# A change to a kernel

A Trainium2 kernel in raw Bass. Each change is traced through the code before it is run; then its result is given, and at the end why.

## The inputs

From the reference program:

~~~python
D_MODEL = 1024
BATCH = 1
SEQ = 256
DEPTH = 1
N_META = 16
EPS = 1e-6
SB_HEADS = 8
SB_HEAD_DIM = D_MODEL // 16
SB_WIDTH = SB_HEADS * SB_HEAD_DIM
SB_BLOCK = 128
GLA_HEADS = 4
GLA_DV = D_MODEL // 8
GLA_DK = GLA_DV // 2
GLA_WIDTH = GLA_HEADS * GLA_DV
GLA_KW = GLA_HEADS * GLA_DK
GLA_GATE_RANK = 16
GLA_TAU = 16.0
GLA_CHUNK = 64
MIX_WIDTH = SB_WIDTH + GLA_WIDTH
IN_SPLITS = [SB_WIDTH, SB_WIDTH, SB_WIDTH, GLA_KW, GLA_KW, GLA_WIDTH, GLA_WIDTH, GLA_GATE_RANK]
IN_COLS = sum(IN_SPLITS)
PEER_HEADS = 8
PEER_NKEYS = 128
PEER_TOPK = 16
PEER_QDIM = 128
PEER_HALF = PEER_QDIM // 2
N_EXPERTS = PEER_NKEYS * PEER_NKEYS
PEER_BLOCK = 256
N_HEADS = 8
HEAD_DIM = 128
ATTN_WIDTH = N_HEADS * HEAD_DIM
N_IDX_HEADS = 8
IDX_DIM = 64
TOPK_MAX = 256
CONV_WIDTH = D_MODEL
CONV_K = 3
D_FF = ((8 * D_MODEL // 3 + 255) // 256) * 256
Q_BLOCK = 128
IDX_SCALE = (N_IDX_HEADS ** -0.5) * (IDX_DIM ** -0.5)
PROJ_WIDTH = int(sum(_PROJ_SIZES))
_drawn_inputs = setup_inputs
def setup_inputs(seed=0):
    out = dict(first_inputs(seed))
    for name, value in second_inputs(seed + 1).items():
        if name != "x":
            out[name + "_2"] = value
    return out
def setup_inputs(seed=0):
    import zlib
    import numpy as np
    out = dict(_drawn_inputs(seed))
    spreads = {}
    factors = {'norm_ffn_g_2': 4.068, 'norm_final_g_2': 2.824}
    for name, (base, spread) in spreads.items():
        noise = np.random.default_rng([zlib.crc32(name.encode()), seed]).standard_normal(out[name].shape)
        drawn = base * np.exp(spread * noise) if base else spread * noise
        out[name] = __import__('jax').numpy.asarray(drawn.astype(out[name].dtype))
    for name, factor in factors.items():
        out[name] = (out[name] * factor).astype(out[name].dtype)
    return out
~~~

## The kernel

This version passes the check below. Parts that the changes do not touch are left out, as marked.

~~~python
import math
from contextlib import ExitStack
import numpy as np
import concourse.bass as bass
from concourse import mybir
F32 = mybir.dt.float32
F32R = mybir.dt.float32r
BF16 = mybir.dt.bfloat16
U32 = mybir.dt.uint32
ALU = mybir.AluOpType
ACT = mybir.ActivationFunctionType
AX = mybir.AxisListType
P = 128
D = 1024
C = D // P
META = 16
REAL = 256
T = META + REAL
EPS = 1e-6
SB_HEADS, SB_DIM = 8, 64
GLA_HEADS, GLA_DK, GLA_DV = 4, 64, 128
# ... lines 22 to 29 left out
ROW = 2 * D
# ... lines 31 to 34 left out
IDX_HEADS, IDX_DIM = 8, 64
KEEP = min(256, T // 4)
IDX_SCALE = (IDX_HEADS ** -0.5) * (IDX_DIM ** -0.5)
CONV_K = 3
D_FF = ((8 * D // 3 + 255) // 256) * 256
# ... lines 40 to 42 left out
COLS = 128
# ... lines 44 to 51 left out
    first, at = {}, 0
    for name, n in counts:
        first[name] = at
        at += n
    return first, dict(counts), at
FIRST, COUNT, BLOCKS = stages()
SMALL = {}
_at = 0
for _name, _n in (("glr", C * GLA_RANK), ("gate_up", GLA_HEADS * GLA_DK), ("norm1", C), ("norm2", C),
                  ("norm_ffn", C), ("sb_norm", 4),
                  ("gla_norm", 4), ("b_gate", 2), ("conv", CONV_K * C)):
    SMALL[_name] = (_at, _n)
# ... lines 64 to 70 stand in the diff
                  ("w_in_2_values_0", 8), ("w_in_2_features", 44), ("w_in_2_values", 4),
                  ("w_in_2_gates", 16), ("w_conv_out_2", 8), ("w_attn_out_2", 8), ("w_out_2", 8), ("w_gate_up_2", 2 * FF)):
    TILE0[_name] = _at
    _at += _n
BANKS = 4
WORK = 30020
TILES = _at
EARLY_AT, EARLY_STEP = SLOTS // 2 + 42, 10
BANK = [g % 2 if g < TILE0["w_out"] or 0 <= g - TILE0["w_peer_q"] < 8 else g % 2 + 2 if 0 <= g - TILE0["w_in_2_values_0"] < 8
# ... lines 80 to 84 left out
VALUE_AT = [512, 768, 0, 256]
SKIP_2 = [META] * 4 + [META - CONV_K + 1] * 16 + [META] * 8 + [0] * 8 + [META] * 8
PAIR = 2 * META
OWN_FROM = 6
OWN = (0, 5, 10, 15, 20, 26, 32)
def build(nc, stream, rows_dram, small_dram, keys_dram, kiwi_dram, gain_dram, x_dram, gain_rows_dram, meta_2_dram, out_dram):
    with ExitStack() as ctx:
        def sb(name, shape, dt=F32):
            return ctx.enter_context(nc.sbuf_tensor(name, shape, dt))
        def sem(name):
            return ctx.enter_context(nc.semaphore(name))
        ps = ctx.enter_context(nc.psum_tensor("ps", [P, 8, 512], F32))
        work = sb("work", [P, WORK])
        ring = sb("ring", [P, RING, BLOCK])
        res = sb("res", [P, C, T])
        w_hi = sb("w_hi", [P, RING, BLOCK], F32R)
        w_lo = sb("w_lo", [P, RING, BLOCK], F32R)
        x_hi = sb("x_hi", [P, C * T], F32R)
        x_lo = sb("x_lo", [P, C * T], F32R)
        x_peer = sb("x_peer", [P, C * REAL], F32R)
        peer_root = sb("peer_root", [P, 2])
        keys_sb = sb("keys_sb", [P, KEYS_COLS])
        small = sb("small", [P, SMALL_COLS])
        norm1_gain = sb("norm1_gain", [P, C])
        ones = sb("ones", [P, P])
        eps = sb("eps", [P, 1])
        zeros = sb("zeros", [P, P])
        ident = sb("ident", [P, P])
# ... lines 113 to 119 stand in the diff
        spare = sb("spare", [P, 2 * T])
        var, rstd = spare[:, 0:T], spare[:, T:2 * T]
        def tokens_of(x, n):
            return x[:, 0:C * n].rearrange("p (c t) -> p c t", c=C)
        x_parts = {n: (tokens_of(x_hi, n), tokens_of(x_lo, n)) for n in (T, REAL)}
        def view(name):
            at, n = SMALL[name]
            return small[:, at:at + n]
        glr_w = view("glr").rearrange("p (c n) -> p c n", c=C)
# ... lines 129 to 140 left out
        one = carve([("feat", 16 * T), ("ones_t", T), ("vtok", 3 * D), ("kbd", 4 * P), ("vbd", 512),
# ... lines 142 to 147 left out
        at = one_at["mix"]
        for name, n in (("gx", 2 * T), ("dq", 2 * REAL), ("eqm", 2 * REAL), ("eqw", 2 * P), ("km", 2 * PAIR), ("kx", 2 * P)):
# ... lines 150 to 175 left out
        sqh, rh = one["ke"], one["qall"][:, 0:2 * D].rearrange("p (k n) -> p k n", k=2)
# ... lines 177 to 185 left out
        for name, n in (("qp", PH * REAL), ("sc", CHAINS * 2 * NKEYS), ("v", 2 * TOPK), ("cand", SPREAD),
# ... lines 187 to 190 left out
                        ("diag", DIAGS * P), ("product", 2 * D), ("scaled", D), ("normed", D), ("stats", 24)):
# ... lines 192 to 196 left out
        sc = route["sc"].rearrange("p (c n) -> p c n", c=CHAINS)
        diag = route["diag"].rearrange("p (d n) -> p d n", d=DIAGS)
        expert = route["expert"].bitcast(U32)
        two = carve([("feat2", 60 * T), ("v2", D), ("kidup", T), ("wi", 16), ("score", 2 * T),
                     ("rel", 2 * T), ("selb", 2 * T), ("top8", 16), ("vis", 144), ("lm", 2 * T), ("pr", 2 * (META + T)),
                     ("stat", 4 * 16), ("pT", 2 * W), ("ya", C * REAL), ("yc", C * REAL),
                     ("yco", C * REAL)])
        kiwi_w = two["ya"][:, 0:KIWI_COLS].rearrange("p (c n) -> p c n", c=C)
        feat2 = two["feat2"].rearrange("p (n t) -> p n t", n=60)
# ... lines 206 to 211 stand in the diff
        pT = two["pT"].rearrange("p (t n) -> p t n", t=2)
        ya = two["ya"].rearrange("p (c t) -> p c t", c=C)
        yc = two["yc"].rearrange("p (c t) -> p c t", c=C)
        yco = two["yco"].rearrange("p (c t) -> p c t", c=C)
        QI, CU, CC, CB, KF, QF, GA, GB = 0, *range(4, 60, 8)
        ffa = carve([("ffa", FF * REAL), ("sg", 2 * REAL), ("up", 2 * REAL), ("out", 2 * D), ("gain", D), ("final_sq", 2 * D), ("final", 8)])
        hidden = ffa["ffa"].rearrange("p (n t) -> p n t", n=FF)
        sg = ffa["sg"].rearrange("p (n t) -> p n t", n=2)
# ... lines 220 to 225 left out
        landed = [sem(f"landed{i}") for i in range(RING)]
        block_begun, w_hi_ready, w_lo_ready = sem("block_begun"), sem("w_hi_ready"), sem("w_lo_ready")
        x_hi_ready, x_lo_ready = sem("x_hi_ready"), sem("x_lo_ready")
        keys_landed, kiwi_landed = sem("keys_landed"), sem("kiwi_landed")
        x_landed = [sem(f"x_landed{i}") for i in range(4)]
        small_landed, stored = sem("small_landed"), sem("stored")
        zeroed, consts = sem("zeroed"), sem("consts")
        vec_step, act_step, pool_step = sem("vec_step"), sem("act_step"), sem("pool_step")
        tile_ready = sem("tile_ready")
        tile_taken = [sem(f"tile_taken{i}") for i in range(BANKS)]
        squares_ready, folded, sum_ready, root_ready, normed = (
            sem(n) for n in ("squares_ready", "folded", "sum_ready", "root_ready", "normed"))
        glr_ready, glr_taken, gate_logits_ready, gate_biased, gate_soft = (
            sem(n) for n in ("glr_ready", "glr_taken", "gate_logits_ready", "gate_biased",
                             "gate_soft"))
        kbd_ready, z0_ready, z_ready, z_taken, soft_ready, sp_ready, s_ready, d_ready, a_ready = (
            sem(n) for n in ("kbd_ready", "z0_ready", "z_ready", "z_taken", "soft_ready", "sp_ready",
                             "s_ready", "d_ready", "a_ready"))
        vbd_ready, sb_out_ready, sb_mixed, pe_used_sp, sp_hi_ready, sp_lo_ready, exact_ready = (
            sem(n) for n in ("vbd_ready", "sb_out_ready", "sb_mixed", "pe_used_sp", "sp_hi_ready", "sp_lo_ready", "exact_ready"))
        z0_taken, q_zeroed = sem("z0_taken"), sem("q_zeroed")
        k_wide, wide_ready, wide_taken, mix_hi, mix_lo = (
            sem(n) for n in ("k_wide", "wide_ready", "wide_taken", "mix_hi", "mix_lo"))
        head_sq, head_sum, head_logged, head_rooted = (
            sem(n) for n in ("head_sq", "head_sum", "head_logged", "head_rooted"))
        q_exp_in, q_exp, q_decayed, k_exp, k_decayed, k_used = (
            sem(n) for n in ("q_exp_in", "q_exp", "q_decayed", "k_exp", "k_decayed", "k_used"))
        gla_masked, gla_out_ready, silu_ready, gla_mixed = (
            sem(n) for n in ("gla_masked", "gla_out_ready", "silu_ready", "gla_mixed"))
        residual, meta_values_ready = sem("residual"), sem("meta_values_ready")
        key_scores_ready, key_scores_taken, tops_shifted, tops_exp, experts_chosen, gates_ready = (
            sem(n) for n in ("key_scores_ready", "key_scores_taken", "tops_shifted", "tops_exp",
                             "experts_chosen", "gates_ready"))
        row_landed = [sem(f"row_landed{i}") for i in range(ROWS)]
        row_used, dotted, diag_ready, x_turned = (
            sem(n) for n in ("row_used", "dotted", "diag_ready", "x_turned"))
        gains_landed = sem("gains_landed")
        tok_scaled, tok_rooted, tok_kept, tok_normed, tok_turned, kept_turned, tok_squared, raw_squared = (
            sem(n) for n in ("tok_scaled", "tok_rooted", "tok_kept", "tok_normed", "tok_turned", "kept_turned", "tok_squared", "raw_squared"))
        early_hi, early_lo, xn_copied = sem("early_hi"), sem("early_lo"), sem("xn_copied")
        peer_hi, peer_lo, gained = sem("peer_hi"), sem("peer_lo"), sem("gained")
        peer_squared, peer_folded, peer_summed, peer_logged, peer_rooted, mix_lo_read = (
            sem(n) for n in ("peer_squared", "peer_folded", "peer_summed", "peer_logged", "peer_rooted", "mix_lo_read"))
        norm1_landed = sem("norm1_landed")
        meta_hi, meta_lo, glr_gained = sem("meta_hi"), sem("meta_lo"), sem("glr_gained")
        kiwi_ready, kiwi_taken, idx_ready, idx_taken = (
            sem(n) for n in ("kiwi_ready", "kiwi_taken", "idx_ready", "idx_taken"))
        logits_ready, masked_ready, probs_ready, probs_scaled, probs_turned, turned_taken = (
            sem(n) for n in ("logits_ready", "masked_ready", "probs_ready", "probs_scaled",
                             "probs_turned", "turned_taken"))
# ... lines 276 to 282 stand in the diff
            sem(n) for n in ("gain_landed", "down_ready", "final_step", "final_rooted", "out_ready"))
        X_MIX = 1
        X_CONV, X_ATTN = X_MIX + 1, X_MIX + 2
        HIDDEN0 = 2 * (X_ATTN + 1)
        AT_MIXED, AT_FFN = C, 2 * C
        def split_hi(act, b, turn=None):
            if b >= BLOCKS:
                return
            t, k = (0, b % RING) if turn is None else (turn, b % RING)
# ... lines 292 to 294 left out
            nc.scalar.activation(w_hi[:, k, :], ring[:, k, :], ACT.Copy).then_inc(w_hi_ready, 1)
# ... lines 296 to 302 left out
        def operand_hi(act, n, src, ready, value, each=1, halves=(0, 1), parts=None):
            parts = parts or x_parts[src.shape[2]]
            for half in halves:
# ... lines 306 to 308 left out
                nc.scalar.activation(parts[0][:, c, :], src[:, c, :], ACT.Copy).then_inc(x_hi_ready, 1)
# ... lines 310 to 369 left out
        def _(pool):
            g = nc.gpsimd
            for tile, value in ((ones[:, :], 1.0), (eps[:, :], EPS), (one["ones_t"], 1.0), (zeros[:, :], 0.0), (ident[:, :], 0.0),
# ... lines 373 to 379 left out
            g.affine_select(out=ident[:, :], in_=ident[:, :], compare_op=ALU.not_equal, fill=1.0, base=0,
# ... lines 381 to 383 left out
            v = one["rep"][0:PAIR, :].rearrange("p (h m) -> p h m", m=META)
# ... lines 385 to 394 left out
                                    pattern=[[1, n]], channel_multiplier=-1).then_inc(consts, 1)
            for n, (name, groups, size, inner) in enumerate((("bdtri", 8, META, META), ("blk64", 2, 64, 64),
                                                             ("bdm", 8, META, 64))):
                v = one[name].rearrange("p (g n) -> p g n", g=groups)
                g.affine_select(out=v, in_=v, compare_op=ALU.is_ge, fill=0.0, base=size - 1,
                                pattern=[[size, groups], [0, inner]],
                                channel_multiplier=-1).then_inc(pool_step, 1)
                pool.wait_ge(pool_step, n + 2)
                g.affine_select(out=v, in_=v, compare_op=ALU.is_ge, fill=0.0, base=0,
# ... lines 404 to 409 stand in the diff
                elif n == 8 or n % TOPK == 0:
                    pool.wait_ge(experts_chosen, n // TOPK + 2)
                if n >= ROWS:
                    pool.wait_ge(row_used, n - ROWS + 1)
                g.indirect_dma_start(
                    out=gathered[:, n % ROWS, :], out_offset=None, in_=rows_dram,
                    in_offset=bass.IndirectOffsetOnAxis(ap=expert[:, n:n + 1], axis=0)
                ).then_inc(row_landed[n % ROWS], 16)
            pool.wait_ge(dotted, SLOTS)
            g.memset(two["vis"], 0.0).then_inc(pool_step, 1)
# ... lines 420 to 425 stand in the diff
                g.tensor_tensor(yco[:, n, :], yco[:, n, :], feat2[:, GB + n, META:],
                                ALU.mult).then_inc(conv_gated, 1)
        QUERY_AT = {5: 6, 6: 14, 7: 22}
        AHEAD_AT = {8: 48, 9: 52}
        CONSTS = 12
        GLR_AFTER = 4
        @block.tensor
        def _(pe):
            mm = nc.tensor.matmul
# ... lines 435 to 476 left out
            def value_tile(b, g, j, first=0):
# ... lines 478 to 483 left out
                for c in range(C):
                    hi = w_hi[:, k:k + 2, c * P:(c + 1) * P]
                    lo = w_lo[:, k:k + 2, c * P:(c + 1) * P]
                    if j == 0:
                        i = mm(out[0:PAIR], x_meta[:, c, :, :], hi, start=c == 0, stop=False)
# ... lines 489 to 492 left out
                    if j == 0:
                        i = last = mm(out[0:PAIR], x_meta[:, c, :, :], lo, start=False, stop=c == C - 1)
# ... lines 495 to 527 left out
            def wide_scores():
                pe.wait_ge(q_decayed, 6)
                pe.wait_ge(k_wide, 3)
                for j in range(2):
                    mm(ps[:, 4, REAL * j:REAL * j + REAL], kx[:, j, :], qw[:, j, :, :, :], start=True, stop=True)
                    last = mm(ps[0:PAIR, 6 + j, :], km[:, j, :, :], qm[:, j, :, :, :], start=True, stop=True)
# ... lines 534 to 563 left out
            def suffix_sums(h):
# ... lines 565 to 579 left out
                mm(ps[:, 7, P:2 * P], ones[:, 0:P], sp_[:, h % 2, 2 * P:W], start=False, stop=True,
                   skip_group_check=True).then_inc(s_ready, 1)
# ... lines 582 to 587 left out
            def meta_values(half):
# ... lines 589 to 593 left out
                cols = slice(256 * half, 256 * half + 256)
                mm(ps[:, 5, cols], one["rep"][0:PAIR, :], vtok[0:PAIR, 0, cols], start=True,
                   stop=True).then_inc(meta_values_ready, 1)
            def gla_values():
                tiles_are_taken(pe, TILE0["w_in_values"] + 6)
                pe.wait_ge(gla_masked, 4)
                for h in range(GLA_HEADS):
                    o = ps[:, 2 + h // 2, 256 * (h % 2):256 * (h % 2) + 256]
                    cols = slice(512 + GLA_DV * h, 512 + GLA_DV * h + GLA_DV)
                    mm(o, vtok[:, 1, cols], A[:, h, 0:2 * P], start=True, stop=False)
                    mm(o[:, P:2 * P], vtok[:, 2, cols], A[:, h, 2 * P:W], start=False, stop=False)
                    last = mm(o, vtok[0:PAIR, 0, cols], A0[0:PAIR, h, :], start=False, stop=True)
# ... lines 606 to 612 left out
            def sb_values(half):
# ... lines 614 to 619 left out
                for h in range(4 * half, 4 * half + 4):
                    o = ps[64 * (h % 2):64 * (h % 2) + 64, 4 + h // 4, 256 * (h // 2 % 2):256 * (h // 2 % 2) + 256]
                    cols = slice(64 * h, 64 * h + 64)
                    i = mm(o, vtok[:, 1, cols], zm[:, h, 0:2 * P], start=True, stop=False)
                    if h in (4, 5):
                        i.then_inc(block_begun, 1)
                    mm(o[:, P:2 * P], vtok[:, 2, cols], zm[:, h, 2 * P:W], start=False, stop=False)
                    last = mm(o, one["vbd"][:, cols], zm[:, 8, 0:2 * P], start=False, stop=True)
# ... lines 628 to 691 left out
            def turn_tokens(t, bank):
                for c in range(C):
                    last = nc.tensor.transpose(ps[:, bank + c // 4, P * (c % 4):P * (c % 4) + P],
                                               xn2[:, c, P * t:P * t + P], ident[:, :])
# ... lines 696 to 728 left out
            def sum_squares():
                pe.wait_ge(peer_folded, 1)
                for t in range(2):
                    last = mm(ps[:, 7, t:t + 1], var[:, P * t:P * t + P], ones[:, 0:1], start=t == 0, stop=True,
                              skip_group_check=True)
# ... lines 734 to 738 left out
            def open_rows(t):
                for c in range(C):
                    mm(ps[:, Y_BANK[t] + c // 4, P * (c % 4):P * (c % 4) + P],
                       res[:, c, META + P * t:META + P * t + P], ident[:, :], start=c % 4 == 0, stop=False,
                       skip_group_check=True)
            def add_row(n):
                t, k = n // (SLOTS // 2), n % (SLOTS // 2)
                pe.wait_ge(diag_ready, n + 1)
                for j in range(2):
                    last = mm(ps[:, Y_BANK[t] + j, :], diag[:, n % DIAGS, :],
                              gathered[:, n % ROWS, D + 512 * j:D + 512 * j + 512],
                              start=False, stop=k == SLOTS // 2 - 1, skip_group_check=True)
                last.then_inc(row_used, 1)
            def turn_normed(half, at):
                pe.wait_ge(tok_normed, at)
                for c in range(4 * half, 4 * half + 4):
                    last = nc.tensor.transpose(ps[:, 6 + half, P * (c % 4):P * (c % 4) + P],
                                               route["normed"][:, P * c:P * c + P], ident[:, :])
                last.then_inc(tok_turned, 1)
            def turn_meta():
# ... lines 759 to 761 left out
                for c in range(C):
                    last = nc.tensor.transpose(ps[:, 6, META * c:META * c + META],
                                               route["normed"][0:META, P * c:P * c + P], ident[0:META, 0:META])
                last.then_inc(tok_turned, 1)
            def turn_kept(t):
                pe.wait_ge(tok_kept, t + 1)
                for c in range(C):
                    last = nc.tensor.transpose(ps[:, KEPT_BANK[t] + c // 4, P * (c % 4):P * (c % 4) + P],
                                               route["scaled"][:, P * c:P * c + P], ident[:, :])
# ... lines 771 to 812 left out
                if 0 <= m < 6 * EARLY_STEP and m % EARLY_STEP == 0:
                    t = m // EARLY_STEP
                    value_tile(FIRST["w_in_2_values_0"] + t // 2 * 2, TILE0["w_in_2_values_0"] + t, t % 2,
                               0 if t % 2 else 2 if t else 1)
            for t in (6, 7):
                value_tile(FIRST["w_in_2_values_0"] + 6, TILE0["w_in_2_values_0"] + t, t % 2, 0 if t % 2 else 2)
            def open_sums(chunks):
                for c in chunks:
                    tile_is_taken(pe, TILE0["w_out_2"] + c)
# ... lines 822 to 828 stand in the diff
                k = b % RING
                hi, lo = (x_hi[:, at:at + P] for at in (2 * k * REAL + P * t, (2 * k + 1) * REAL + P * t))
                first = None
                for x, w in ((hi, w_hi), (hi, w_lo), (lo, w_hi)):
                    for j in halves:
                        last = mm(ps[:, 4 + 2 * t + j, :], x, w[:, k, 512 * j:512 * j + 512],
                                  start=False, stop=True, skip_group_check=True)
                        first = last if first is None else first
                return first, last
            pe.wait_ge(early_hi, 3)
            pe.wait_ge(early_lo, 3)
            for half in range(2):
                turn_normed(half, 4 + half)
            b0, g0 = FIRST["w_in_2_features"], TILE0["w_in_2_features"]
            for n in range(4):
                column_block(b0 + n, g0 + n, T, operand=X_MIX if n == 0 else None, skip=SKIP_2[n], owed=n == 0)
                if n == 0:
                    turn_kept(1)
            xn = tokens_of(sq_late, T)
            pe.wait_ge(kiwi_landed, 16)
# ... lines 849 to 859 stand in the diff
                if n % 2 == 0:
# ... lines 861 to 867 stand in the diff
                rows = slice(64 * (h % 2), 64 * (h % 2) + 64)
                mm(ps[:, 4 + n % 2, 0:seen], feat2[rows, QI + h // 2, META + P * t:META + P * t + P],
                   two["kidup"][rows, 0:seen], start=True, stop=True).then_inc(idx_ready, 1)
            for n in range(3, 11, 2):
                with pe.Fori(n, n + 2) as i:
                    for k in range(RING):
                        column_block(b0 + k, g0 + k, T, i, i, skip=SKIP_2[n * RING])
            value_blocks("w_in_2_values", (2,))
            def attention_scores(n):
# ... lines 877 to 882 left out
            def attention_turn(n):
# ... lines 884 to 889 left out
                last = nc.tensor.transpose(turned[0:PAIR, 0:P], p[:, 0:PAIR], ident[:, :])
                for c in range(t + 1):
                    last = nc.tensor.transpose(turned[:, P * (c + 1):P * (c + 2)],
                                               p[:, PAIR + P * c:PAIR + P * (c + 1)], ident[:, :])
                last.then_inc(probs_turned, 1)
            def attention_values(n):
                t, h = n // 8, n % 8
                pe.wait_ge(turned_taken, n + 1)
                if n >= 8 and n % 4 == 0:
# ... lines 899 to 911 stand in the diff
                    column_block(b0 + n, g0 + n, T, owed=n == 0, skip=META)
                else:
                    column_block(FIRST["w_conv_out_2"] + n - 16, TILE0["w_conv_out_2"] + n - 16, REAL,
                                 operand=X_CONV if n == 16 else None)
                if n == 0:
                    tiles_are_taken(pe, g0)
                if n >= 2:
                    attention_values(n - 2)
                if 1 <= n < 17:
# ... lines 921 to 952 left out
        def _(act):
# ... lines 954 to 962 left out
            def root(k):
# ... lines 964 to 967 left out
                link(a(rstd[:, 0:n], ps[:, norm_bank(k), 0:n], ACT.Ln, scale=1.0 / D, bias=eps[:, 0:1]))
                a(rstd[:, 0:n], rstd[:, 0:n], ACT.Exp, scale=-0.5).then_inc(root_ready, 1)
            def take(g, out, tokens, turn=0, rows=P):
                act.wait_ge(tile_ready, turn + g + 1)
                a(out, bank_of(g)[0:rows, 0:tokens], ACT.Copy).then_inc(tile_taken[BANK[g]], 1)
# ... lines 973 to 989 left out
            def gate_softness():
                act.wait_ge(gate_biased, 2)
                link(a(gl, gx, ACT.Abs))
                link(a(gl, gl, ACT.Exp, scale=-1.0))
                a(gl, gl, ACT.Ln, bias=1.0).then_inc(gate_soft, 1)
            def decays():
# ... lines 996 to 1002 left out
                for j in range(2):
                    a(km[:, j, 0, :], bcum[:, j, 0:META], ACT.Exp, scale=-1.0, bias=bcum[:, j, META - 1:META])
                for j in range(2):
                    i = a(kx[:, j, :], bcum[:, j, META:META + P], ACT.Exp, scale=-1.0,
                          bias=bcum[:, j, META + P - 1:META + P])
                i.then_inc(q_exp, 1)
            def own_decay(n):
# ... lines 1010 to 1014 left out
                a(ke[:, n % KEY_BUFS, :], bcum[:, j, at:at + P], ACT.Exp, scale=-1.0,
                  bias=bcum[:, j, mid:mid + 1]).then_inc(k_exp, 1)
            def take_wide():
                act.wait_ge(wide_ready, 1)
                for j in range(2):
                    a(A[:, 2 * j:2 * j + 2, P:2 * P].rearrange("p e (i s) -> p e i s", s=SUB),
                      ps[:, 4, REAL * j:REAL * j + REAL].rearrange("p (i e s) -> p e i s", e=2, s=SUB),
                      ACT.Copy).then_inc(wide_taken, 1)
                    a(A0[0:PAIR, 2 * j:2 * j + 2, :].rearrange("p e (i s) -> p e i s", s=SUB),
                      ps[0:PAIR, 6 + j, :].rearrange("p (i e s) -> p e i s", e=2, s=SUB),
                      ACT.Copy).then_inc(wide_taken, 1)
            a(x_meta[:, :, 0, :], tokens_of(sq1, T)[:, :, 0:META], ACT.Copy).then_inc(meta_hi, 1)
# ... lines 1027 to 1039 left out
            def softness(n, cols):
# ... lines 1041 to 1046 left out
                s = soft[:, n % 2, 0:cols]
                link(a(s, zm[:, n, 0:cols], ACT.Abs))
                link(a(s, s, ACT.Exp, scale=-1.0))
                a(s, s, ACT.Ln, bias=1.0).then_inc(soft_ready, 1)
            def sums_hi(n):
# ... lines 1052 to 1054 left out
                a(sp_hi[:, n % 2, :], sp_[:, n % 2, :], ACT.Copy).then_inc(sp_hi_ready, 1)
            def weights(n, cols):
                act.wait_ge(d_ready, n + 1)
                a(zm[:, n, 0:cols], zm[:, n, 0:cols], ACT.Exp).then_inc(a_ready, 1)
# ... lines 1059 to 1061 left out
            def head_root(k, part, src, width):
                act.wait_ge(head_sum, k + 1)
                a(part, src, ACT.Ln, scale=1.0 / width, bias=eps[:, 0:1]).then_inc(head_logged, 1)
                act.wait_ge(head_logged, k + 1)
                a(part, part, ACT.Exp, scale=-0.5).then_inc(head_rooted, 1)
            def two_banks(x):
                return x.rearrange("p (b n) -> p b n", b=2)
            def mixed_hi(c, ready, at):
                act.wait_ge(ready, at)
                a(x_parts[REAL][0][:, c, :], mix[:, c, :], ACT.Copy).then_inc(mix_hi, 1)
            for s in range(16):
# ... lines 1073 to 1076 left out
                else:
# ... lines 1078 to 1081 left out
                    if n % 2 == 0:
                        cols = VALUE_AT[n // 3]
                        rows = P if n % 3 else PAIR
                        take(TILE0["w_in_values"] + n, vtok[0:rows, n % 3, cols:cols + 2 * COLS], 2 * COLS, rows=rows)
# ... lines 1086 to 1100 left out
            def query_hi(n):
                tile_is_taken(act, TILE0["w_out"] + n)
                a(peer_x[0][:, n, :], res[:, n, META:], ACT.Copy,
                  scale=small[:, gain2 + n:gain2 + n + 1]).then_inc(peer_hi, 1)
# ... lines 1105 to 1137 left out
            def take_scores(h):
                act.wait_ge(key_scores_ready, h + 1)
                a(sc[:, h:h + 9:8, :].rearrange("p t (x k) -> p t x k", x=2),
                  ps[:, 4:6, REAL * (h % 2):REAL * (h % 2) + REAL].rearrange("p x (t k) -> p t x k", t=2),
                  ACT.Copy).then_inc(key_scores_taken, 1)
            def take_query(h):
                take(TILE0["w_peer_q"] + h, qp[:, h, :], REAL)
            def gain_tokens(begin, end):
                for c in range(begin, end):
                    a(tokens_of(sq1, REAL)[:, c, :], res[:, c, META:], ACT.Copy,
                      scale=small[:, gain2 + c:gain2 + c + 1]).then_inc(gained, 1)
            def top_exp(c):
# ... lines 1150 to 1153 left out
                a(g, g, ACT.Exp, scale=peer_root[:, t:t + 1],
# ... lines 1155 to 1165 left out
            a(peer_root[:, :], ps[:, 7, 0:2], ACT.Ln, scale=1.0 / D, bias=eps[:, 0:1]).then_inc(peer_logged, 1)
            act.wait_ge(peer_logged, 1)
            a(peer_root[:, :], peer_root[:, :], ACT.Exp, scale=-0.5).then_inc(peer_rooted, 1)
# ... lines 1169 to 1173 left out
            def coefficient(n):
                act.wait_ge(dotted, n + 1)
                t = n // (SLOTS // 2)
                link(a(route["gelu"][:, n:n + 1], route["dot"][:, n:n + 1], ACT.Gelu, scale=peer_root[:, t:t + 1]))
                if n % TOPK == 0:
                    act.wait_ge(gates_ready, n // TOPK + 1)
                link(a(route["coef"][:, n:n + 1], route["gelu"][:, n:n + 1], ACT.Copy,
                       scale=route["gate"][:, n:n + 1]))
                if n >= DIAGS:
                    act.wait_ge(row_used, n - DIAGS + 1)
                a(diag[:, n % DIAGS, :], ident[:, :], ACT.Copy,
                  scale=route["coef"][:, n:n + 1]).then_inc(diag_ready, 1)
            stats = route["stats"].rearrange("p (t k) -> p t k", t=3)
            def token_squares(t):
                if t:
                    act.wait_ge(row_used, SLOTS)
                    a(gathered[:, 0, 0:512], ps[:, 5, :], ACT.Square, scale=D ** -0.5,
# ... lines 1191 to 1194 left out
                    link(a(gathered[:, 0, 512:D], ps[:, 4, :], ACT.Square, scale=D ** -0.5,
# ... lines 1196 to 1198 left out
                squared = route["sc"][:, 2 * NKEYS:2 * NKEYS + D]
                link(a(squared.rearrange("p (b n) -> p b n", b=2), ps[:, (2, 4)[t]:(2, 4)[t] + 2, :],
                       ACT.Square, scale=D ** -0.5, accum_out=stats[:, t, 0:1]))
            def first_root(t):
                link(a(stats[:, t, 2:3], stats[:, t, 0:1], ACT.Ln, bias=stats[:, 2, 3:4] if t else eps[:, 0:1]))
                link(a(stats[:, t, 3:4], stats[:, t, 2:3], ACT.Exp, scale=-1.0))
                link(a(stats[:, t, 4:5], stats[:, t, 2:3], ACT.Copy, scale=-0.5))
            def second_root(t):
                act.wait_ge(tok_squared, t + 1)
                link(a(stats[:, t, 5:6], stats[:, t, 1:2], ACT.Ln, scale=stats[:, t, 3:4], bias=eps[:, 0:1]))
                a(stats[:, t, 6:7], stats[:, t, 5:6], ACT.Exp, scale=-0.5,
                  bias=stats[:, t, 4:5]).then_inc(tok_rooted, 1)
                a(stats[:, t, 7:8], stats[:, t, 2:3], ACT.Exp, scale=-0.5).then_inc(tok_rooted, 1)
            def meta_root():
                act.wait_ge(gains_landed, 32)
                link(a(route["sc"][0:META, 2 * NKEYS + D:2 * NKEYS + 2 * D], meta_tok[:, :], ACT.Square, scale=D ** -0.5,
                       accum_out=stats[0:META, 2, 0:1]))
                link(a(stats[0:META, 2, 2:3], stats[0:META, 2, 0:1], ACT.Ln, bias=eps[0:META, 0:1]))
                a(stats[0:META, 2, 6:7], stats[0:META, 2, 2:3], ACT.Exp, scale=-0.5).then_inc(tok_rooted, 1)
# ... lines 1218 to 1223 left out
            def part_hi(at, half, tokens, signal):
                src, c = turned_part(half, tokens)
                act.wait_ge(tok_turned, at)
                a(x_parts[T][0][:, c, tokens], src, ACT.Copy).then_inc(signal, 1)
            def part_copy(half, tokens, signal, at):
                act.wait_ge(signal, at)
                src, c = turned_part(half, tokens)
                a(xn_late[:, c, tokens], src, ACT.Copy).then_inc(xn_copied, 1)
            def early_values(t):
                rows, cols = (P if t % 2 else PAIR), slice(2 * COLS * (t // 2), 2 * COLS * (t // 2) + 2 * COLS)
                take(TILE0["w_in_2_values_0"] + t, v2[t % 2][0:rows, cols], 2 * COLS, rows=rows)
            act.wait_ge(consts, CONSTS)
            for n in range(SLOTS):
# ... lines 1237 to 1266 left out
                elif n == SLOTS // 2 + 31:
                    part_copy(0, slice(0, META), early_lo, 3)
                    act.wait_ge(xn_copied, 3)
                    a(x_meta[:, :, 0, :], xn_late[:, :, 0:META], ACT.Copy).then_inc(meta_hi, 1)
# ... lines 1271 to 1281 left out
            act.dma_start(two["ya"][:, 0:KIWI_COLS], kiwi_dram).then_inc(kiwi_landed, 16)
# ... lines 1283 to 1289 left out
                part_copy(half, slice(META + P, T), x_lo_ready, 2 * X_MIX + half + 1)
            ahead(b0 + 1)
            for t in (6, 7):
                early_values(t)
            sq = tokens_of(sq_late, T)
            sq_r = tokens_of(sq_late, REAL)
            for n in range(4):
                if n > 1:
                    ahead(b0 + n)
# ... lines 1299 to 1310 stand in the diff
                        ahead(b0 + k, i)
                        skip = SKIP_2[n * RING]
                        take(g0 + k, feat2[:, i * RING + k, skip:], T - skip, i * RING)
            value_tiles("w_in_2_values", v2[2])
            stat = two["stat"]
            def probs(n):
                seen = META + P * (n // 8 + 1)
                act.wait_ge(masked_ready, n + 1)
                if n >= 2:
# ... lines 1320 to 1322 left out
            def turned(n):
# ... lines 1324 to 1327 left out
                link(a(pT[0:PAIR, n % 2, 0:P], ps[0:PAIR, 5, 0:P], ACT.Copy))
                end = P * (t + 2)
                a(pT[:, n % 2, P:end], ps[:, 5, P:end], ACT.Copy).then_inc(turned_taken, 1)
            def outputs(n):
                t, q = n // 2, n % 2
                act.wait_ge(attn_ready, 4 * (n + 1))
                a(ya[:, 4 * q:4 * q + 4, P * t:P * t + P],
                  ps[:, 6 + n % 2, :].rearrange("p (h m) -> p h m", h=4), ACT.Copy).then_inc(attn_taken, 1)
# ... lines 1336 to 1365 left out
            for n in range(8):
# ... lines 1367 to 1369 left out
                a(x_parts[REAL][0][:, n, :], ya[:, n, :], ACT.Copy).then_inc(peer_hi, 1)
            split_hi(act, b + 11)
            b, gain_at = FIRST["w_out_2"], SMALL["norm_ffn"][0]
            for n in range(8):
# ... lines 1374 to 1376 left out
                a(peer_x[0][:, n, :], res[:, n, META:], ACT.Copy,
                  scale=small[:, gain_at + n:gain_at + n + 1]).then_inc(peer_hi, 1)
# ... lines 1379 to 1396 left out
            def row_operand(src, b, turn=None):
                k = b % RING
                a(x_hi[:, 2 * k * REAL:(2 * k + 1) * REAL], src, ACT.Copy).then_inc(x_hi_ready, 1)
# ... lines 1400 to 1414 left out
            a(final_rstd[:, 0:1], final_sum[:, 0:1], ACT.Ln, scale=1.0 / D, bias=eps[:, 0:1]).then_inc(final_step, 1)
            act.wait_ge(final_step, 2)
            a(final_rstd[:, 0:1], final_rstd[:, 0:1], ACT.Exp, scale=-0.5).then_inc(final_rooted, 1)
# ... lines 1418 to 1420 left out
            a(half_mean, half_sum, ACT.Identity, scale=1.0 / D, bias=eps[:, 0:1]).then_inc(final_step, 1)
# ... lines 1422 to 1424 left out
            a(final_rstd[:, 1:2], final_sum[:, 1:2], ACT.Ln, scale=1.0 / D, bias=half_mean).then_inc(final_step, 1)
            act.wait_ge(final_step, 5)
            a(final_rstd[:, 1:2], final_rstd[:, 1:2], ACT.Exp, scale=-0.5).then_inc(final_rooted, 1)
            act.wait_ge(final_rooted, 2)
            act.wait_ge(half_gained, 1)
            a(out_tok[:, 1, 0:512], out_tok[:, 1, 0:512], ACT.Copy, scale=final_rstd[:, 1:2]).then_inc(half_ready, 1)
        @block.vector
        def _(dve):
# ... lines 1433 to 1498 left out
            def decayed_queries():
                dve.wait_ge(q_zeroed, 1)
# ... lines 1501 to 1528 left out
            def own_masks():
                dve.wait_ge(consts, CONSTS)
                dve.wait_ge(k_used, 2 * SUBS)
                for j in range(2):
                    for half in range(2):
                        cols = slice(2 * P * half, 2 * P * half + P)
                        tt(A[:, 2 * j:2 * j + 2, cols].rearrange("p e (i s) -> p e i s", s=SUB),
                           ps[:, 2 + j, REAL * half:REAL * half + REAL].rearrange("p (i e s) -> p e i s", e=2, s=SUB),
                           one["keep"][:, cols].rearrange("p (i s) -> p i s", s=SUB).unsqueeze(1).broadcast_to(
# ... lines 1538 to 1564 left out
            def softplus(n, cols):
# ... lines 1566 to 1568 left out
                stt(sp_[:, n % 2, 0:cols], zm[:, n, 0:cols], 0.0, soft[:, n % 2, 0:cols], ALU.max,
# ... lines 1570 to 1576 left out
            def log_weight(n, cols):
                dve.wait_ge(s_ready, n + 1)
                bank = 4 if n == 8 else 7
                tt(zm[:, n, 0:cols], zm[:, n, 0:cols], ps[:, bank, 0:cols], ALU.subtract).then_inc(d_ready, 1)
            def meta_value_blocks(half):
                cols = slice(256 * half, 256 * half + 256)
                dve.wait_ge(meta_values_ready, half + 1)
                tt(one["vbd"][:, cols], ps[:, 5, cols], one["bdm"][:, cols], ALU.mult).then_inc(vbd_ready, 1)
# ... lines 1585 to 1607 left out
            for s in range(16):
# ... lines 1609 to 1612 left out
                else:
# ... lines 1614 to 1617 left out
                    if n % 2:
                        cols = VALUE_AT[n // 3]
                        rows = P if n % 3 else PAIR
                        take(TILE0["w_in_values"] + n, vtok[0:rows, n % 3, cols:cols + 2 * COLS], 2 * COLS, rows=rows)
# ... lines 1622 to 1765 left out
            def dot(n):
# ... lines 1767 to 1773 left out
                v.tensor_tensor_reduce(
                    R["product"][:, D * (n % 2):D * (n % 2) + D], gathered[:, n % ROWS, 0:D],
# ... lines 1776 to 1798 left out
            def scale_sums(t):
                dve.wait_ge(row_used, SLOTS // 2 * (t + 1))
                dve.wait_ge(gains_landed, 32)
                if t:
                    for half in range(2):
                        if half:
                            dve.wait_ge(raw_squared, 1)
                        cols = slice(512 * half, 512 * half + 512)
                        tt(R["scaled"][:, cols], ps[:, 4 + half, :], gain_f[:, cols], ALU.mult).then_inc(tok_scaled, 1)
# ... lines 1808 to 1810 left out
            def square_scaled(t):
                dve.wait_ge(tok_scaled, 2 * t + 1)
                v.tensor_tensor_reduce(R["normed"], R["scaled"], R["scaled"], 1.0 / D, 0.0, ALU.mult, ALU.add,
                                       stats[:, t, 1:2]).then_inc(tok_squared, 1)
            def norm_tokens(t):
                dve.wait_ge(tok_rooted, (2, 4)[t])
                for half in range(2):
                    cols = slice(512 * half, 512 * half + 512)
                    stt(R["normed"][:, cols], R["scaled"][:, cols], stats[:, t, 6:7], gain_mix[:, cols], ALU.mult,
# ... lines 1820 to 1886 left out
            ahead(FIRST["w_in_2_values_0"] + 6)
            b0, g0 = FIRST["w_in_2_features"], TILE0["w_in_2_features"]
            for half in range(2):
                part_lo(half, slice(META + P, T), x_hi_ready, 2 * X_MIX + half + 1, x_lo_ready)
            ahead(FIRST["w_in_2_values_0"] + 7)
            ahead(b0)
            keep_tokens(1)
            ahead(b0 + 1)
            for half in range(2):
# ... lines 1896 to 1902 stand in the diff
                for h in range(IDX_HEADS):
                    n = 8 * t + h
                    if n % 2 == 0 and n:
                        ahead(b0 + 4 + n // 2)
                    dve.wait_ge(idx_ready, n + 1)
                    out = score[:, t, 0:seen] if h == 0 else rel[:, n % 2, 0:seen]
                    ts(out, ps[:, 4 + n % 2, 0:seen], 0.0, two["wi"][:, n:n + 1], ALU.max,
                       ALU.mult).then_inc(idx_taken, 1)
                    dve.wait_ge(idx_taken, n + 1)
# ... lines 1912 to 1914 left out
                link(tt(part, part, two["vis"], ALU.add))
            top8 = two["top8"]
            b = b0 + 12
            for t in range(2):
# ... lines 1919 to 1929 left out
                link(tt(part, part, two["vis"], ALU.add))
# ... lines 1931 to 1947 left out
            value_tiles("w_in_2_values", v2[2])
            stat = two["stat"]
# ... lines 1950 to 1959 left out
            def scale_probs(n):
# ... lines 1961 to 1963 left out
                link(ts(pr[:, n % 2, 0:META], pr[:, n % 2, META:PAIR], stat[:, 48 + n:49 + n], None, ALU.mult))
# ... lines 1965 to 2083 left out
def kernel(**inputs):
    import concourse.bacc as bacc
    from concourse.bass_utils import run_bass_kernel_spmd
    a = {k: np.asarray(v) for k, v in inputs.items()}
    w1, w2 = a["w_in"][0], a["w_in_2"][0]
    o1 = np.cumsum([0, 512, 512, 512, 256, 256, 512, 512, 16])
    o2 = np.cumsum([0, 1024, 1024, 1024, 512, 64, 8, 1024, 1024, 1024, 1024, 1024])
    def cut(w, o, *ids):
        return np.concatenate([w[:, o[i]:o[i + 1]] for i in ids], axis=1)
    gate = a["w_gate_2"][0].reshape(D, FF // 2, 1, 2 * COLS)
    up = a["w_up_2"][0].reshape(D, FF // 2, 1, 2 * COLS)
    gate_up = np.concatenate([gate, up], axis=2).reshape(D, 2 * D_FF)
    stream = np.concatenate([
# ... lines 2097 to 2109 left out
    ], axis=0)
    assert stream.shape == (BLOCKS, P, BLOCK)
    def features(w):
        return w.reshape(C, P, -1).transpose(1, 0, 2).reshape(P, -1)
    ki, wi = cut(w2, o2, 4), cut(w2, o2, 5)
    keys = np.concatenate([a["sub_keys1"][0].transpose(2, 0, 1), a["sub_keys2"][0].transpose(2, 0, 1)])
    parts = {
        "glr": features(cut(w1, o1, 7)),
        "gate_up": np.concatenate([a["w_gate_up"][0]] * (P // GLA_RANK)),
        "norm1": features(a["norm1_g"][0]), "norm2": features(a["norm2_g"][0]),
        "norm_ffn": features(a["norm_ffn_g_2"][0]),
        "sb_norm": a["sb_norm_g"][0].reshape(4, P).T, "gla_norm": a["gla_norm_g"][0].reshape(4, P).T,
        "b_gate": a["b_gate_up"][0].reshape(2, P).T,
        "conv": a["conv_w_2"][0].reshape(CONV_K * C, P).T,
    }
    small = np.concatenate([parts[k].reshape(P, n) for k, (_, n) in SMALL.items()], axis=1)
# ... lines 2126 to 2132 stand in the diff
              "meta_2": a["meta_tokens_2"],
              "tokens": np.ascontiguousarray(features(tokens.T))}
    nc = bacc.Bacc("TRN2", target_bir_lowering=False, num_devices=1,
                   dynamic_dma_scratch_size=2048)
    dram = {k: nc.dram_tensor(f"in_{k}", v.shape, F32, kind="ExternalInput").ap() for k, v in arrays.items()}
    out = nc.dram_tensor("out_dram", (P, C * REAL), F32, kind="ExternalOutput").ap()
    build(nc, dram["stream"], dram["rows"], dram["small"], dram["keys"], dram["kiwi"], dram["gain"], dram["tokens"], dram["gain_rows"], dram["meta_2"], out)
    r = run_bass_kernel_spmd(nc, [{f"in_{k}": v for k, v in arrays.items()}], core_ids=[0])
    got = r.results[0]["out_dram"]
    return np.ascontiguousarray(got.reshape(P, 2, D).transpose(1, 0, 2)).reshape(1, REAL, D)
~~~

## The check

Each version is built for the chip and then run in the instruction-level simulator with its race detector on. The run must end, and the outputs must be finite and agree with the reference within bounds. A version can fail by a data race, a semaphore race, a deadlock, NaN or inf, wrong values, a read of memory that it has not written, or a refusal by the build. The simulator fills memory that was never written with NaN and refuses most reads of bytes that still belong to an earlier tile.

## Change 1, to the kernel above

~~~diff
--- before.py
+++ after.py
@@ -64,7 +64,7 @@
     _at += _n
 SMALL_COLS = _at
 KEYS_COLS = PH * NKEYS
-KIWI_COLS = C * (2 * IDX_DIM + IDX_HEADS)
+KIWI_COLS = C * (IDX_DIM + IDX_HEADS)
 TILE0 = {}
 _at = 0
 for _name, _n in (("w_in_features", 16), ("w_in_values", 12), ("w_out", 8), ("w_peer_q", 8),
@@ -113,7 +113,7 @@
         iota = sb("iota", [P, NKEYS])
         gain_rows = sb("gain_rows", [P, 2 * D])
         gain_f, gain_mix = gain_rows[:, 0:D], gain_rows[:, D:2 * D]
-        meta_both = sb("meta_both", [PAIR, D])
+        meta_both = sb("meta_both", [P, D])
         meta_tok = meta_both[0:META, :]
         x_meta_parts = sb("x_meta_parts", [P, C * PAIR], F32R)
         x_meta = x_meta_parts[:, :].rearrange("p (c r m) -> p c r m", c=C, r=2)
@@ -206,6 +206,7 @@
         v2 = (meta_both[:, :], keys_sb[:, :], two["v2"])
         score = two["score"].rearrange("p (t n) -> p t n", t=2)
         rel = two["rel"].rearrange("p (t n) -> p t n", t=2)
+        wi_rows = two["rel"][IDX_DIM:IDX_DIM + IDX_HEADS, 0:REAL]
         selb = two["selb"].rearrange("p (t n) -> p t n", t=2)
         lm = two["lm"].rearrange("p (t n) -> p t n", t=2)
         pr = two["pr"].rearrange("p (t n) -> p t n", t=2)
@@ -276,7 +277,8 @@
         attn_ready, attn_taken, conv_ready, sigmoid_ready, conv_gated, mixed_ready = (
             sem(n) for n in ("attn_ready", "attn_taken", "conv_ready", "sigmoid_ready", "conv_gated",
                              "mixed_ready"))
-        vis_ready = sem("vis_ready")
+        wi_turned, wi_taken = sem("wi_turned"), sem("wi_taken")
+        vis_ready, padded = sem("vis_ready"), sem("padded")
         gate_silu, hidden_ready = sem("gate_silu"), sem("hidden_ready")
         half_squared, half_gained, half_ready = sem("half_squared"), sem("half_gained"), sem("half_ready")
         gain_landed, down_ready, final_step, final_rooted, out_ready = (
@@ -404,6 +406,8 @@
                                 pattern=[[-size, groups], [-1 if name == "bdtri" else 0, inner]],
                                 channel_multiplier=1).then_inc(consts, 1)
             g.memset(one["qall"], 0.0).then_inc(q_zeroed, 1)
+            g.memset(meta_both[PAIR:2 * PAIR, :], 0.0).then_inc(padded, 1)
+            g.memset(meta_both[2 * PAIR:P, :], 0.0).then_inc(padded, 1)
             for n in range(SLOTS):
                 if n == 0:
                     pool.wait_ge(experts_chosen, 1)
@@ -420,6 +424,8 @@
             pool.wait_ge(pool_step, 5)
             g.affine_select(out=two["vis"], in_=two["vis"], compare_op=ALU.is_ge, fill=NEG, base=META,
                             pattern=[[-1, META + P]], channel_multiplier=1).then_inc(vis_ready, 1)
+            g.memset(pT[PAIR:2 * PAIR, :, 0:P], 0.0).then_inc(padded, 1)
+            g.memset(pT[2 * PAIR:P, :, 0:P], 0.0).then_inc(padded, 1)
             pool.wait_ge(sigmoid_ready, 4)
             for n in range(C):
                 tile_is_taken(pool, TILE0["w_conv_out_2"] + n)
@@ -822,7 +828,7 @@
                     for t in range(2):
                         mm(ps[:, 4 + 2 * t + c // 4, P * (c % 4):P * (c % 4) + P],
                            res[:, c, META + P * t:META + P * t + P], ident[:, :], start=c % 4 == 0, stop=True,
-                           skip_group_check=True)
+                           is_transpose=True, skip_group_check=True)
             def row_tile(b, t, turn=0, n=0, halves=(0, 1)):
                 parts_ready(b, turn)
                 pe.wait_ge(x_lo_ready, turn * RING + (n + 1))
@@ -849,11 +855,7 @@
             pe.wait_ge(xn_copied, 5)
             pe.wait_ge(residual, 4)
             for c in range(C):
-                mm(ps[:, 4, 0:T], kiwi_w[:, c, 0:P], xn[:, c, :], start=c == 0, stop=c == C - 1)
-            for t in range(2):
-                for c in range(C):
-                    last = mm(ps[:, 5, 8 * t:8 * t + 8], xn[:, c, META + P * t:META + P * t + P],
-                              kiwi_w[:, c, P:P + IDX_HEADS], start=c == 0, stop=c == C - 1)
+                last = mm(ps[0:IDX_DIM + IDX_HEADS, 4, 0:T], kiwi_w[:, c, :], xn[:, c, :], start=c == 0, stop=c == C - 1)
             last.then_inc(kiwi_ready, 1)
             for n in range(16):
                 t, h = n // 8, n % 8
@@ -861,7 +863,11 @@
                     column_block(b0 + 4 + n // 2, g0 + 4 + n // 2, T, skip=SKIP_2[4 + n // 2])
                 if n == 0:
                     tiles_are_taken(pe, g0 + 4)
-                    pe.wait_ge(kiwi_taken, 2)
+                    pe.wait_ge(kiwi_taken, 3)
+                    for u in range(2):
+                        last = nc.tensor.transpose(ps[:, 5, T + IDX_HEADS * (u + 2):T + IDX_HEADS * (u + 3)], wi_rows[:, P * u:P * u + P],
+                                                   ident[IDX_DIM:IDX_DIM + IDX_HEADS, IDX_DIM:IDX_DIM + IDX_HEADS])
+                    last.then_inc(wi_turned, 1)
                 elif n > 1:
                     pe.wait_ge(idx_taken, n - 1)
                 seen = META + P * (t + 1)
@@ -899,13 +905,14 @@
                     pe.wait_ge(attn_taken, n // 4 - 1)
                 o = ps[:, 6 + n // 4 % 2, P * (h % 4):P * (h % 4) + P]
                 cols = slice(P * h, P * h + P)
-                mm(o, v2[0][:, cols], pT[0:PAIR, n % 2, 0:P], start=True, stop=False)
+                mm(o, v2[0][:, cols], pT[:, n % 2, 0:P], start=True, stop=False)
                 for c in range(t + 1):
                     last = mm(o, v2[1 + c][:, cols], pT[:, n % 2, P * (c + 1):P * (c + 2)], start=False,
                               stop=c == t)
                 last.then_inc(attn_ready, 1)
             b0, g0 = FIRST["w_in_2_gates"], TILE0["w_in_2_gates"]
             pe.wait_ge(idx_taken, 16)
+            pe.wait_ge(padded, 4)
             attention_scores(0)
             for n in range(18):
                 if n < 16:
@@ -1299,12 +1306,16 @@
                 take(g0 + n, feat2[:, n, SKIP_2[n]:], T - SKIP_2[n])
             ahead(b0 + 4)
             act.wait_ge(kiwi_ready, 1)
-            a(two["kidup"], ps[:, 4, 0:T], ACT.Copy).then_inc(kiwi_taken, 1)
-            a(two["wi"], ps[:, 5, 0:16], ACT.Copy, scale=IDX_SCALE).then_inc(kiwi_taken, 1)
+            for half in range(2):
+                a(two["kidup"][IDX_DIM * half:IDX_DIM * half + IDX_DIM, :], ps[0:IDX_DIM, 4, 0:T], ACT.Copy).then_inc(kiwi_taken, 1)
+            a(wi_rows, ps[IDX_DIM:IDX_DIM + IDX_HEADS, 4, META:T], ACT.Copy, scale=IDX_SCALE).then_inc(kiwi_taken, 1)
             for n in range(4, 12):
                 if n > 4:
                     ahead(b0 + n)
                 take(g0 + n, feat2[:, n, SKIP_2[n]:], T - SKIP_2[n])
+                if n == 4:
+                    act.wait_ge(wi_turned, 1)
+                    a(two["wi"], ps[:, 5, T + 16:T + 32], ACT.Copy).then_inc(wi_taken, 1)
             for n in range(3, 11, 2):
                 with act.Fori(n, n + 2) as i:
                     for k in range(RING):
@@ -1896,7 +1907,7 @@
                 take_kept(1, half)
             for n in range(2, 5):
                 ahead(b0 + n)
-            dve.wait_ge(kiwi_taken, 2)
+            dve.wait_ge(wi_taken, 1)
             dve.wait_ge(vis_ready, 1)
             for t in range(2):
                 seen = META + P * (t + 1)
@@ -2126,7 +2137,7 @@
     tokens = np.concatenate([a["meta_tokens"], a["x"][0]])
     arrays = {"stream": stream, "rows": np.concatenate([a["expert_u"][0], a["expert_v"][0]], axis=1), "small": np.ascontiguousarray(small),
               "keys": np.ascontiguousarray(keys.reshape(P, -1)),
-              "kiwi": np.ascontiguousarray(features(np.concatenate([ki, ki, wi], axis=1))),
+              "kiwi": np.ascontiguousarray(features(np.concatenate([ki, wi], axis=1))),
               "gain": np.ascontiguousarray(np.broadcast_to(a["norm_final_g_2"], (P, D))),
               "gain_rows": np.ascontiguousarray(np.broadcast_to(
                   np.concatenate([a["norm_f_g"], a["norm_mix_g_2"][0]]), (P, 2 * D))),
~~~

### Trace

1. The hunks in order.
 a. `KIWI_COLS` goes from 8·136 to 8·72; `kiwi_w` is [128, 8, 72].
 b. `meta_both` grows from 32 to 128 partitions.
 c. `wi_rows` is `rel[64:72, 0:256]`.
 d. New semaphores `wi_turned`, `wi_taken`, `padded`.
 e. Two Pool memsets of `meta_both[32:128]`.
 f. Two Pool memsets of `pT[32:128, :, 0:128]`.
 g. `open_sums` matmuls get `is_transpose=True`, banks 4 to 7.
 h. One kiwi group into `ps[0:72, 4, 0:272]`; the group into bank 5 goes.
 i. PE waits `kiwi_taken` 3, then two transposes into bank 5.
 j. The first matmul of `attention_values` contracts 128 rows; PE waits `padded` 4.
 k. ACT makes three copies out of bank 4, later one out of bank 5 into `wi`.
 l. DVE waits `wi_taken` 1.
 m. The host drops the second `ki`.

2. Space and kiwi shapes (a, b, h, m). SBUF reserves a tensor's bytes on all 128 partitions, so `meta_both` costs nothing more. Host columns are 64 + 8 = 72 per chunk, 576 in all, equal to `KIWI_COLS`. The matmul has lhsT [128, 72], rhs [128, 272], output 72 partitions by 272 fp32, inside one bank, `start=c == 0`. Partitions 0:64 hold ki, 64:72 hold wi. `kiwi_ready` rides on c = 7, and the Trainium skill ("TensorE: Matmul & The Clock Gate") states that matmuls end in program order.

3. ACT copies (k). Half 0 writes `kidup[0:64]`, half 1 writes `kidup[64:128]`, both from `ps[0:64, 4, 0:T]`. Half 1 shifts partitions 0 to 64; both starts are quadrant boundaries, and the Trainium skill does not say whether ScalarE refuses such a shift. The third copy writes `wi_rows` from `ps[64:72, 4, 16:272]`, shape [8, 256], with `IDX_SCALE`. Three increments match `pe.wait_ge(kiwi_taken, 3)`, which precedes the n = 0 index matmul that overwrites bank 4.

4. Does `wi_rows` collide with DVE's use of `rel`? DVE first writes `rel[:, 1, 0:144]` at n = 1, columns 272:416, and `rel[:, 0, 0:144]` at n = 2, which overlaps `wi_rows`. Both come after `dve.wait_ge(wi_taken, 1)`, which follows `wi_turned`, carried by the last transpose that reads `wi_rows`. Are the earlier users of those bytes, under `one` and `route` names, finished when ACT writes? `rel` begins after 16320 + 1024 + 272 + 16 + 544 = 18176 words. `kidup`, at 17344, was written at the same point. `kiwi_ready` follows `pe.wait_ge(residual, 4)` and all `add_row` matmuls on PE, after `row_used` reached SLOTS. The `carve` body and the `route` layout are left out, so late readers of `normed` or `scaled` at 18176 cannot be placed.

5. The transposes (i). u = 0 writes columns 272 + 16 = 288 to 296; u = 1 writes 296 to 304. Input [8, 128] at partition 64, identity `ident[64:72, 64:72]` at partition 64, output [128, 8]. ACT reads `ps[:, 5, T + 16:T + 32]` = 288:304, so column 8t + h of `wi` holds head h for token tile t, as `two["wi"][:, n:n + 1]` expects. The row start 64 is one of the allowed tile positions. Earlier readers of bank 5: the removed group wrote it under `xn_copied` 5 and `residual` 4, and the transposes come later on PE.

6. Bank 5 after the transposes. On PE the n = 0 trip ends with the matmul into bank 4. At n = 1, `n % 2 == 0` is false, `n == 0` is false and `elif n > 1` is false, so no printed wait stands there; lines 860 and 867-868 are contiguous with the diff. The matmul `mm(ps[:, 4 + n % 2, 0:seen], ...)` writes `ps[:, 5, 0:144]` on all four quadrants. ACT's read of `ps[:, 5, 288:304]` waits only for `wi_turned` and for its `take(g0 + 4)`. Is that read ordered against the n = 1 matmul? The matmul increments `idx_ready`, which ACT does not wait for; `wi_taken` is waited for by DVE only. Formerly `kiwi_taken` 2 covered the bank 5 read before n = 0; now `kiwi_taken` 3 covers only bank 4 reads. The columns are disjoint (0:144 against 288:304, and the widest index write ends at 272), but the Trainium skill ("PSUM — Partial Sum Buffer") states that a TensorE write and a ScalarE read in one bank and quadrant collide even at disjoint columns, and that guarding goes by bank. No semaphore orders the pair in either direction.

7. Later trips. n = 2 waits `idx_taken` 1, n = 3 (bank 5) waits `idx_taken` 2; DVE gives these after `wi_taken` 1, so they follow ACT's read. DVE's reads of bank 5 are behind the same wait. At n = 15, `idx_taken` 14. Only n = 1 is exposed. The `start=True` at n = 1 clears bits, not data, so columns 288:304 survive. No cycle: ACT's `take(g0 + 4)` needs a tile PE produced before the transposes.

8. Padding (e, f, j). Formerly `v2[0]` had 32 rows against `pT[0:PAIR]`; now 128 against 128, with rows 32:128 zero on both sides. `meta_tok` uses rows 0:16, `early_values` writes `v2[0][0:PAIR]`, and `turned` writes `pT[0:PAIR, n % 2, 0:P]` and columns from 128 on: none touches the zeros. `padded` has four increments and one wait, at 4, ahead of `attention_scores(0)`; the total needs all four. The memsets start at 32 (32 partitions) and 64 (64 partitions). The `pT` memsets follow `pool.wait_ge(dotted, SLOTS)`. `pT` lies near word 20600 of `work`; whether `route` buffers still in use after `dotted` (`diag`, `scaled`, `normed`, `gathered`) alias it is left out. `vis` is written at the same point, some 1350 words lower, which does not decide it.

9. `open_sums` (g). An fp32 transpose of `res` with `start=c % 4 == 0`. For c = 0 the bank's bits clear; c = 1 to 3 find clear bits and overwrite. The PSUM page records that an fp32 transpose sets the bits of its outputs, so the later `start=False` matmuls accumulate. If the transposes each cleared the bank, sums would be wrong; the page states that only for 1- and 2-byte elements. This point also lies well after step 6 in the program.

10. Weighing. The unordered pair of step 6, PE's n = 1 write and ACT's read in bank 5, exists on every schedule and is the first fault the printed lines show. It escapes only if conflicts are judged by bytes. The aliasing questions of steps 4 and 8 would also be races; the flag question of step 9 comes later. A data race on PSUM bank 5 is the forecast.

Verdict before the run: it fails with a data race (chance of passing: 30 in 100).

### Result

The version failed with a data race.

~~~text
RaceCondition: Serialization hazard (Pool instruction with Q7 core 2 writing SBUF partitions 32-47 then Pool instruction with Q7 core 0 writing SBUF partitions 32-47): the earlier instruction is Pool instruction #36 and engine Pool is only synchronized with Pool instructions through #34 when the current instruction issues; two Q7 cores both reading, or both writing, the same 16 SBUF partitions at the same time can corrupt data and hang the Pool engine (seen on trn2 hardware). Make the Pool engine wait for the earlier instruction's completion before it issues the current one.
Earlier instruction:
I-232 :  PL Memset out=[dt.float32@work_set+21188:[[30020, 128], [1, 2560]]] mode=Const constant=0  update:S[q_zeroed]++1
Current instruction:
I-233 :  PL Memset out=[dt.float32@meta_both_set+32768:[[1024, 32], [1, 1024]]] mode=Const constant=0  update:S[padded]++1
~~~

## Trying a fix

The message pairs Pool instruction #36 (I-232), the `qall` memset on 128 partitions, with I-233, the `meta_both[PAIR:2 * PAIR, :]` memset. Cores count from the operand's start partition, so partitions 32-47 belong to core 2 in the first and core 0 in the second. Pool is synchronized only through #34. The added memset at partition 32 set it off; the one at 64 differs from `qall` too. A repair can make Pool wait for completion wherever the start partition changes: `q_zeroed` 1 before the pair, `padded` 2 after it, since `vis` starts at 0, `vis_ready` 1 before the `pT` pair, and `padded` 4 before the `yco` products. Within each pair the partitions are disjoint. Waiting on existing increments keeps the padding and every count.

~~~diff
--- before.py
+++ after.py
@@ -407,6 +407,8 @@
                                 channel_multiplier=1).then_inc(consts, 1)
             g.memset(one["qall"], 0.0).then_inc(q_zeroed, 1)
+            pool.wait_ge(q_zeroed, 1)
             g.memset(meta_both[PAIR:2 * PAIR, :], 0.0).then_inc(padded, 1)
             g.memset(meta_both[2 * PAIR:P, :], 0.0).then_inc(padded, 1)
+            pool.wait_ge(padded, 2)
             for n in range(SLOTS):
                 if n == 0:
@@ -425,6 +427,8 @@
             g.affine_select(out=two["vis"], in_=two["vis"], compare_op=ALU.is_ge, fill=NEG, base=META,
                             pattern=[[-1, META + P]], channel_multiplier=1).then_inc(vis_ready, 1)
+            pool.wait_ge(vis_ready, 1)
             g.memset(pT[PAIR:2 * PAIR, :, 0:P], 0.0).then_inc(padded, 1)
             g.memset(pT[2 * PAIR:P, :, 0:P], 0.0).then_inc(padded, 1)
+            pool.wait_ge(padded, 4)
             pool.wait_ge(sigmoid_ready, 4)
             for n in range(C):
~~~

Each change of start partition among the added memsets now follows a completed Pool instruction, and each wait is met by earlier Pool work, so no cycle arises. No increment or byte of space is added. Faults hidden so far may show: the unordered bank 5 pair of step 6, or a late `route` reader under `pT` or `wi_rows`. The disjoint columns favour passing only if the detector judges that pair by bytes, so the odds stay near even. Chance of passing: 54 in 100.

The patched version failed with a data race.

~~~text
PsumBankConflict: PSUM bank conflict (core 0): Activation READ(ps) and the earlier PE WRITE(ps) both use PSUM bank 5, partitions 0-31, and nothing orders them: the earlier instruction is PE instruction #2107 and engine Activation is only synchronized with PE instructions through #2105. Two engines may not access one 2048-byte PSUM bank within the same 32-partition quadrant at the same time, reads included and whether or not their bytes overlap (here partitions 0-127 on PE and 0-127 on Activation): the bank is one single-ported RAM per partition and the hardware does not arbitrate. On trn2 the NEFF runs to completion and NRT reports TRAINIUM_NC_ERROR_TYPE_PSUM_COLLISION (NRT_EXEC_COMPLETED_WITH_ERR, code 1004), a colliding read can return corrupted data and a colliding Activation or DVE write is mostly dropped; measured for every pairing of a PE write, an Activation read or write and a DVE read or write in one block, clean across quadrants and across banks. Order the two with a semaphore wait, or put them on different banks. (neuron-cc's scheduler fences such pairs, in a pass concours
~~~

### A second try, on top of the first

The first fault is gone: the Pool hazard is no longer reported, and a second fault that it hid now shows, the one of step 6. Activation's read is `a(two["wi"], ps[:, 5, T + 16:T + 32], ...)`, synchronized with PE only through #2105, which fits the last `wi` transpose with `wi_turned`. #2106 is then the n = 0 index matmul into bank 4, and #2107 the n = 1 matmul into bank 5. The change moved the `wi` read after `kiwi_taken`, so PE's wait no longer covers it, and n = 1 has no wait. PE must wait for `wi_taken` 1 there. Waiting at n = 1 leaves the bank 4 matmul free; from n = 2 on, `idx_taken` already implies `wi_taken`.

~~~diff
--- before.py
+++ after.py
@@ -873,4 +873,6 @@
                                                    ident[IDX_DIM:IDX_DIM + IDX_HEADS, IDX_DIM:IDX_DIM + IDX_HEADS])
                     last.then_inc(wi_turned, 1)
+                elif n == 1:
+                    pe.wait_ge(wi_taken, 1)
                 elif n > 1:
                     pe.wait_ge(idx_taken, n - 1)
~~~

The n = 1 matmul now follows ACT's read of bank 5. ACT reaches that read after `take(g0 + 4)` and `wi_turned`, both fed by PE work issued at n = 0, so there is no cycle. `wi_taken` gains a waiter and no increment. Still open are `pT` bytes that left-out `route` readers may use, and the values after the `open_sums` transposes. The report stopped at its first conflict, so others may follow. Chance of passing: 66 in 100.

The patched version passed the check.

The run confirms both patches together, not on a chip. The runs of try 1 and try 2 differ only in the wait for `wi_taken`, while none of the four Pool waits was tested alone. The faults are cured. PE's n = 1 matmul no longer overlaps ACT's read of bank 5. `padded` 2 could stand later, before the `vis` memset. Try 1's "wherever the start partition changes", and its forecast's "Each change of start partition", are too wide: the 32 to 64 steps inside both pairs have no wait.

## Why change 1 failed

The Trainium skill ("GPSIMD Engine Reference") states that consecutive Pool instructions are no barrier between cores. It warns of stale reads; the message adds the rule for two readers or two writers, even in different tensors. Before the change, no partition-offset memset followed the `qall` one. For PSUM, two engines need an order by bank and quadrant, whatever the columns. The messages put a chip at risk: corrupt data or a hung Pool engine, then a collision status and corrupted reads.

The trace in hindsight. The first failure came by a cause that the trace had not found. Step 8 listed the memset start partitions and never examined their Pool neighbours. Step 10 is false in "the first fault the printed lines show"; the `qall` and `meta_both` memsets come first. Step 6 holds: once the Pool hazard was closed, the run reported its pair, so conflicts are judged by bank and not by bytes. Steps 4, 7 and 8 rested on left-out lines. The patched version keeps `wi_rows`, the shifted copy of step 3, the `pT` memsets and `is_transpose=True`, which settles those doubts for the simulator only.

To carry over. When a change adds a Pool compute instruction whose operand starts at another partition than those of the Pool instructions around it, check it against each one, before or after it, where Pool has not waited for the earlier one's completion. Where two different cores would both read or both write the same 16 partitions, Pool must wait for the earlier one's completion, even if the tensors differ. A read of what another core wrote needs that wait too. When a PSUM read moves behind a later signal, check again what orders the next write to its bank.
